# A change to a kernel

A Trainium2 kernel in raw Bass. Each change is traced through the code before it is run; then its result is given, and at the end why.

## The inputs

From the reference program:

~~~python
D_MODEL = 1024
BATCH = 1
SEQ = 128
DEPTH = 2
DEC_BATCH = 1
DEC_SEQ = 512
PAST_LEN = 128
GRID_W = 64
HEAD_DIM = 64
N_DIR = 2
ATT_WIDTH = 3 * D_MODEL // 8
ATT_HEADS = ATT_WIDTH // HEAD_DIM
ATT_KV_HEADS = 2
ATT_GROUP = ATT_HEADS // ATT_KV_HEADS
KV_WIDTH = ATT_KV_HEADS * HEAD_DIM
WINDOW = 128
ATT_BLOCK = 128
ATT_SCALE = HEAD_DIM ** -0.5
ROPE_BASE = 10000.0
SSD_WIDTH = 3 * D_MODEL // 8
SSD_HEADS = SSD_WIDTH // HEAD_DIM
SSD_STATE = 64
SSD_GROUPS = 2
SSD_CONV = 5
SSD_CHUNK = 128
SSD_CONV_CH = SSD_WIDTH + 2 * SSD_GROUPS * SSD_STATE
RWKV_WIDTH = D_MODEL // 4
RWKV_HEADS = RWKV_WIDTH // HEAD_DIM
RWKV_W_RANK = 64
RWKV_A_RANK = 64
RWKV_G_RANK = 128
RWKV_COLS = 3 * RWKV_WIDTH + RWKV_W_RANK + RWKV_A_RANK + RWKV_G_RANK
RWKV_GN_EPS = 64e-5
RWKV_SPLITS = (RWKV_WIDTH, 2 * RWKV_WIDTH, 3 * RWKV_WIDTH, 3 * RWKV_WIDTH + RWKV_W_RANK, 3 * RWKV_WIDTH + RWKV_W_RANK + RWKV_A_RANK)
IN_COLS = sum(IN_SIZES)
DEEPNORM_ALPHA = (2 * DEPTH) ** 0.25
~~~

The reference program's inputs, by name, type and shape:

~~~text
x_prompt: float32 [1, 128, 1024]
x_sample: float32 [1, 512, 1024]
cache_k: float32 [1, 2, 128, 2, 64]
cache_v: float32 [1, 2, 128, 2, 64]
state_ssd: float32 [1, 2, 2, 6, 64, 64]
state_rwkv: float32 [1, 2, 2, 4, 64, 64]
c: float32 [1, 1024]
c_ctx: float32 [1024]
w_mod: float32 [2, 1024, 6144]
b_mod: float32 [2, 6144]
w_in: float32 [2, 1024, 2700]
w_out: float32 [2, 1024, 1024]
attn_sink: float32 [2, 6]
ssd_conv_w: float32 [2, 5, 640]
ssd_conv_b: float32 [2, 640]
ssd_dt_bias: float32 [2, 2, 6]
ssd_a_log: float32 [2, 2, 6]
ssd_d: float32 [2, 6]
ssd_norm_w: float32 [2, 384]
rwkv_mu: float32 [2, 1024]
rwkv_w0: float32 [2, 2, 256]
rwkv_w_up: float32 [2, 2, 64, 256]
rwkv_a0: float32 [2, 2, 256]
rwkv_a_up: float32 [2, 2, 64, 256]
rwkv_g_up: float32 [2, 128, 256]
rwkv_k_k: float32 [2, 256]
rwkv_k_a: float32 [2, 256]
rwkv_r_k: float32 [2, 4, 64]
rwkv_gn_w: float32 [2, 256]
rwkv_gn_b: float32 [2, 256]
ln1_w: float32 [2, 1024]
ln1_b: float32 [2, 1024]
ln2_w: float32 [2, 1024]
ln2_b: float32 [2, 1024]
ffn_w_in: float32 [2, 1024, 5632]
ffn_w_out: float32 [2, 2816, 1024]
~~~

## The kernel

This version passes the check below. Parts that the changes do not touch are left out, as marked.

~~~python
from contextlib import ExitStack
import numpy as np
import concourse.bass as bass
import concourse.mybir as mybir
ALU = mybir.AluOpType
ACT = mybir.ActivationFunctionType
F32 = mybir.dt.float32
F32R = mybir.dt.float32r
AX = mybir.AxisListType
P = 128
D = 1024
KT = D // P
# ... lines 13 to 15 left out
TOK = CTX + LAT
NCH = TOK // P
# ... lines 18 to 33 left out
TQ, TK_, TV, TZ, TX, TB, TC, TR, TKK, TVV, TWA, TG = 0, 3, 4, 5, 8, 11, 12, 13, 15, 17, 19, 20
# ... lines 35 to 73 left out
SCR_SIZE = 11776
# ... lines 75 to 83 left out
SS_ = place(("xb", 2560), ("cs0", 384), ("cs", 1536), ("sp", 1920), ("ea", 768), ("g", 1536), ("cbm", 512),
# ... lines 85 to 92 left out
class Track:
    def __init__(self, eng, own):
        self.eng, self.own_sem, self.count, self.last = eng, own, {}, None
    def sig(self, ins, sem):
        ins.then_inc(sem, 1)
        self.count[id(sem)] = self.count.get(id(sem), 0) + 1
        self.last = (sem, self.count[id(sem)])
    def own(self, ins):
        self.sig(ins, self.own_sem)
    def hold(self):
        self.eng.wait_ge(*self.last)
def build(nc, stream, xin, consts, conds, bmods, vecs, rows, kctx, vctx, lora, gup, ssd0, rwkv0,
          y_out, k_out, v_out, ssd_out, rwkv_out):
    ctx = ExitStack()
    with ctx:
        def sb(name, shape):
            return ctx.enter_context(nc.sbuf_tensor(name, shape, F32))
        def sem(name):
            return ctx.enter_context(nc.semaphore(name))
# ... lines 112 to 120 left out
        scr = at("scr", [P, SCR_SIZE], base)
# ... lines 122 to 124 left out
        mix = at("mix", [P, KT, TOK], wbase)
# ... lines 126 to 151 left out
        def V(name, j=0, n=1):
            return vc[:, VEC[name] + j:VEC[name] + j + n]
# ... lines 154 to 157 left out
        def bank(i, n=512, a=0):
            return ps[:, i, a:a + n]
        def S(where, name, n, a=0):
            a = where[name] + a
            return scr[:, a:a + n]
        def T(t):
            return proj[:, t, 0:TOK]
        def ch(t, c):
            return proj[:, t, P * c:P * c + P]
# ... lines 167 to 175 left out
        s_dve = sem("s_dve")
# ... lines 177 to 194 left out
        s_cen = sem("s_cen")
        s_sq = sem("s_sq")
        s_var = sem("s_var")
        s_std = sem("s_std")
        s_hat = sem("s_hat")
        s_raw = sem("s_raw")
        s_sum = sem("s_sum")
        s_ln = sem("s_ln")
        a_v = sem("a_v")
        a_vt = sem("a_vt")
        a_rot = sem("a_rot")
        a_rope = sem("a_rope")
        a_score = sem("a_score")
        a_max = sem("a_max")
        a_exp = sem("a_exp")
        a_tr = sem("a_tr")
        a_trsb = sem("a_trsb")
        a_pv = sem("a_pv")
        a_nms = sem("a_nms")
        a_es = sem("a_es")
        a_on = sem("a_on")
        a_ot = sem("a_ot")
        a_out = sem("a_out")
        c_conv = sem("c_conv")
        c_silu = sem("c_silu")
        c_dtx = sem("c_dtx")
        c_dte = sem("c_dte")
        c_a = sem("c_a")
        c_cum = sem("c_cum")
        c_ecum = sem("c_ecum")
        c_dtend = sem("c_dtend")
        c_tr = sem("c_tr")
        c_xb = sem("c_xb")
        c_xe = sem("c_xe")
        c_st = sem("c_st")
        c_cs = sem("c_cs")
        c_sp = sem("c_sp")
        c_cb = sem("c_cb")
        c_cbm = sem("c_cbm")
        c_rh = sem("c_rh")
        c_arg = sem("c_arg")
# ... lines 236 to 241 stand in the diff
        c_yf = sem("c_yf")
        c_gate = sem("c_gate")
        c_sq = sem("c_sq")
        c_var = sem("c_var")
        c_std = sem("c_std")
        r_mu = sem("r_mu")
        r_sum = sem("r_sum")
        r_scl = sem("r_scl")
        r_shift = sem("r_shift")
        r_act = sem("r_act")
        r_wps = sem("r_wps")
        r_sig = sem("r_sig")
        r_gps = sem("r_gps")
        r_g = sem("r_g")
        r_ksq = sem("r_ksq")
        r_kps = sem("r_kps")
        r_kstd = sem("r_kstd")
        r_kk = sem("r_kk")
        r_cum = sem("r_cum")
        r_exp = sem("r_exp")
        r_kd = sem("r_kd")
        r_ops = sem("r_ops")
        r_bon = sem("r_bon")
        r_bps = sem("r_bps")
        r_bv = sem("r_bv")
        r_v = sem("r_v")
        r_vt = sem("r_vt")
        r_gmat = sem("r_gmat")
        r_gsb = sem("r_gsb")
        r_lvl = sem("r_lvl")
        r_mt0 = sem("r_mt0")
        r_m0ps = sem("r_m0ps")
        r_m0 = sem("r_m0")
        r_xps = sem("r_xps")
        r_xsb = sem("r_xsb")
        r_mps = sem("r_mps")
        r_msb = sem("r_msb")
        r_tps = sem("r_tps")
        r_tsb = sem("r_tsb")
        r_tkps = sem("r_tkps")
        r_tk = sem("r_tk")
# ... lines 283 to 302 left out
        def barrier(eng, tr, n):
            tr.hold()
# ... lines 305 to 329 left out
        def padded(i):
            return TX <= i < N_IN
# ... lines 332 to 392 left out
        def _(sp):
            sp.dma_start(con[:], consts).then_inc(s_const, 16)
            sp.dma_start(cond[:], conds).then_inc(s_const, 16)
            sp.dma_start(bm[:], bmods).then_inc(s_const, 16)
            for n in range(NS):
                if n == MOD_FIRST // 2:
                    sp.dma_start(xt[:], xin).then_inc(s_x, 16)
                if n >= RING:
                    sp.wait_ge(*used_by[n - RING])
                sp.dma_start(ring[:, n % RING].rearrange("p k n -> p (k n)"), stream[n])\
                  .then_inc(s_slot[n % RING], 16)
            for k in range(KT):
                sp.wait_ge(s_ln, 8 * (2 * DEPTH - 1) + k + 1)
                sp.dma_start(y_out[:, k], xt[:, k]).then_inc(s_y, 16)
            sp.wait_ge(s_y, 16 * KT)
            sp.wait_ge(s_out, 64 * DEPTH)
        @block.tensor
        def _(pe):
            tr = Track(pe, s_pe)
            mm = nc.tensor.matmul
# ... lines 413 to 420 left out
            def tp(out, in_):
                return nc.tensor.transpose(out, in_, C("ident"))
            turned = [0, 0]
            def mod_rows(l, i, b, ks=range(KT)):
                w = take(l, i)
                for k in ks:
                    ins = mm(ps[0:2, b, 0:256], cond[:, k, :], w[:, k, :], start=(k == 0), stop=(k == KT - 1))
                if ks[-1] == KT - 1:
                    tr.sig(ins, s_modps)
            def mod_turn(i):
                first = i < MOD_FIRST
                turned[first] += 1
                pe.wait_ge(s_modrow[first], turned[first])
# ... lines 434 to 449 left out
            def terms(out, a_hi, a_lo, b_hi, b_lo, first, last):
                mm(out, a_hi, b_hi, start=first, stop=False)
                mm(out, a_lo, b_hi, start=False, stop=False)
                return mm(out, a_hi, b_lo, start=False, stop=last)
# ... lines 454 to 474 left out
            def norm(n, last):
# ... lines 476 to 478 left out
                for a, b in HALVES:
                    ins = mm(pair(2)[:, a:b], C("ones"), rstd[:, a:b], start=True, stop=True)
                tr.sig(ins, s_mu)
                for k in range(KT):
                    pe.wait_ge(s_sq, KT * n + k + 1)
                    for a, b in HALVES:
                        ins = mm(pair(3)[:, a:b], C("ones"), t2[:, k % 2, a:b], start=(k == 0),
                                 stop=(k == KT - 1))
                    tr.sig(ins, s_var)
            def attention(l):
                for c in range(NCH):
                    ins = tp(psf[:, P * c:P * c + P], ch(TV, c))
                tr.sig(ins, a_v)
                for t in range(4):
                    if t >= 2:
                        pe.wait_ge(a_rope, 4 * l + t - 1)
                    tr.sig(mm(bank(2 + t % 2), C("perm"), proj[:, TQ + t, CTX:TOK], start=True, stop=True),
# ... lines 496 to 501 left out
                def scores(u):
# ... lines 503 to 509 left out
                    for hh in range(2):
                        r = slice(HD * hh, HD * hh + HD)
                        b = 2 * (u % 2) + hh
                        q = ch(TQ + t, qb)[r]
                        own = kc[r, :] if qb else ch(TK_, 0)[r]
                        ins = mm(ps[:, b, 0:CTX], q, own, start=True, stop=True)
                        if blocks:
                            a = CTX + P * blocks[0]
                            ins = mm(ps[:, b, P:P + P * len(blocks)], q,
                                     proj[r, TK_, a:a + P * len(blocks)], start=True, stop=True)
                    tr.sig(ins, a_score)
                def turn(u):
# ... lines 522 to 527 left out
                    for hh in range(2):
                        for j in range(1 + len(keys(qb))):
                            ins = tp(ps[:, 4 + hh, P * j:P * j + P],
                                     S(SA_, "e", P, 1024 * (u % 2) + 512 * hh + P * j))
                    tr.sig(ins, a_tr)
                def values(u):
# ... lines 534 to 538 left out
                    for hh in range(2):
                        for j in range(1 + len(blocks)):
# ... lines 541 to 544 left out
                            ins = mm(bank(6, HD, P * t + HD * hh),
# ... lines 546 to 548 left out
                def out(qb):
                    pe.wait_ge(a_on, 5 * l + qb + 1)
                    for t in range(ATT_T):
                        ins = tp(bank(4, P, P * t), S(SA_, "osb", P, P * t))
                    tr.sig(ins, a_ot)
                scores(0)
                for u in range(15):
                    if u + 1 < 15:
                        scores(u + 1)
                    if u:
                        mod_turn(MOD_FIRST + u - 1)
                    mod_rows(l, MOD_FIRST + u, 7, range(KT // 2))
                    turn(u)
                    mod_rows(l, MOD_FIRST + u, 7, range(KT // 2, KT))
                    values(u)
                    if u % 3 == 0 and u:
                        out(u // 3 - 1)
                mod_turn(MOD_SLOTS - 2)
                mod_rows(l, MOD_SLOTS - 1, 7)
                out(4)
                mod_turn(MOD_SLOTS - 1)
            def ssd(l):
                pe.wait_ge(s_mod, 2 * l + 2)
                if l + 1 < DEPTH:
                    mod_first(l + 1)
                pe.wait_ge(c_a, l + 1)
                sm = SS_["small"]
                af, ab = scr[:, sm:sm + 30], scr[:, sm + 30:sm + 60]
                mm(bank(4, 30, 0), C("incf"), af, start=True, stop=True)
                mm(bank(4, 30, 30), C("incb"), ab, start=True, stop=True)
                mm(bank(4, 30, 60), C("strb"), af, start=True, stop=True)
                mm(bank(4, 30, 90), C("strf"), ab, start=True, stop=True)
                ins = mm(bank(4, 60, 120), C("ones"), scr[:, sm:sm + 60], start=True, stop=True)
                tr.sig(ins, c_cum)
                for c in range(NCH):
                    if c == 0:
                        pe.wait_ge(c_silu, 5 * l + 5)
                    if c >= 2:
                        pe.wait_ge(c_xb, 5 * l + c - 1)
                    for i, t in enumerate((TX, TX + 1, TX + 2, TB)):
                        ins = tp(bank(c % 2, P, P * i), ch(t, c))
                    tr.sig(ins, c_tr)
# ... lines 591 to 598 stand in the diff
                        r = slice(HD * g, HD * g + HD)
# ... lines 600 to 606 stand in the diff
                        mm(bank(2 + g, 384), C("strb"), S(SS_, "cs", 384, 384 * g), start=True, stop=False)
# ... lines 608 to 624 stand in the diff
                        for d in range(2):
# ... lines 626 to 637 stand in the diff
                        ins = mm(pair(0)[:, a:b], C("ones"), t2[:, t % 2, a:b], start=(t == 0), stop=(t == 2))
                    tr.sig(ins, c_var)
            def states(l, c):
                pe.wait_ge(c_xb, 5 * l + c + 1)
                pe.wait_ge(c_xe, 5 * l + c + 1)
                if c >= 2:
                    pe.wait_ge(c_cs, 5 * l + c - 1)
                for g in range(2):
                    for d in range(2):
                        ins = mm(ps[HD * g:HD * g + HD, 2 + c % 2, 192 * d:192 * d + 192],
                                 S(SS_, "xb", HD, 512 * c + 384 + HD * g),
                                 S(SS_, "xd", 192, 384 * d + 192 * g), start=True, stop=True)
                tr.sig(ins, c_st)
            def rwkv_features(l):
                if l + 1 < DEPTH:
                    pe.wait_ge(s_mod, 2 * l + 3)
                pe.wait_ge(r_act, 2 * l + 2)
                for hp in range(2):
                    if hp:
                        pe.wait_ge(r_g, 2 * l + 1)
                    for a, b in HALVES:
                        ins = mm(pair(2)[:, a:b], gu[:, P * hp:P * hp + P], T(TG)[:, a:b], start=True, stop=True)
                    tr.sig(ins, r_gps)
                    pe.wait_ge(r_ksq, 2 * l + hp + 1)
                    if hp:
                        pe.wait_ge(r_kstd, 2 * l + 1)
                    for a, b in HALVES:
                        ins = mm(pair(3)[:, a:b], C("blk"), t2[:, hp, a:b], start=True, stop=True)
                    tr.sig(ins, r_kps)
                for i, (d, hp) in enumerate(RW_UNITS):
                    for w in range(2):
                        if i:
                            pe.wait_ge(r_sig, 8 * l + 2 * (i - 1) + w + 1)
                        r = slice(HD * w, HD * w + HD)
                        for a, b in HALVES:
                            ins = mm(pair(w)[:, a:b], lo[r, d, P * hp:P * hp + P], T(TWA)[r, a:b],
                                     start=True, stop=True)
                        tr.sig(ins, r_wps)
                for hp in range(2):
                    pe.wait_ge(r_bon, 2 * l + hp + 1)
                    for a, b in HALVES:
                        ins = mm(pair(2 + hp)[:, a:b], C("blk"), T(TWA + hp)[:, a:b], start=True, stop=True)
                    tr.sig(ins, r_bps)
            def rwkv_scan(l):
                for c in range(NCH):
                    for hp in range(2):
                        ins = tp(psf[:, 256 * c + P * hp:256 * c + P * hp + P], ch(TVV + hp, c))
                tr.sig(ins, r_v)
                def products(i, d):
# ... lines 687 to 693 left out
                    for w in range(2):
                        for hp in range(2):
                            for par in range(2):
                                r = slice(HD * par, HD * par + HD)
                                ins = mm(bank(2 * w + par, 256, 256 * hp),
# ... lines 699 to 701 left out
                def level_x(i, j):
                    for d in range(2):
# ... lines 704 to 708 left out
                        for q in range(4):
                            ins = mm(bank(4 + 2 * d, P, P * q), lv_(d)[:, P * q:P * q + P],
                                     S(SR_, "m", P, 512 * d + P * q), start=True, stop=True)
                        tr.sig(ins, r_xps)
                def level_turn(i, j):
                    for d in range(2):
                        pe.wait_ge(r_msb, x_count(l, i, d, j))
                        for q in range(4):
                            ins = tp(bank(5 + 2 * d, P, P * q), S(SR_, "m", P, 512 * d + P * q))
                        tr.sig(ins, r_tps)
                def level_m(i, j):
                    for d in range(2):
# ... lines 721 to 723 left out
                        for q in range(4):
                            x = S(SR_, "x", P, 512 * d + P * q)
                            mt = mt_of(i, d)[:, P * q:P * q + P]
                            if j < 6:
                                ins = mm(bank(5 + 2 * d, P, P * q), mt, x, start=True, stop=True)
                            else:
                                ins = mm(bank(5 + 2 * d, P, P * q), x, mt, start=True, stop=True)
                        tr.sig(ins, r_mps)
                def start_inverse(i):
                    for d in range(2):
# ... lines 734 to 737 left out
                        for q in range(4):
                            ins = tp(bank(5 + 2 * d, P, P * q), mt_of(i, d)[:, P * q:P * q + P])
                        tr.sig(ins, r_m0ps)
                def chain_right(c):
                    pe.wait_ge(r_gsb, 4 * (5 * l + min(c + 2, NCH)))
                    for d in range(2):
                        for w in range(2):
                            for hp in range(2):
                                ins = tp(bank(d, P, 256 * w + P * hp),
# ... lines 747 to 751 left out
                    for par in range(2):
                        r = slice(HD * par, HD * par + HD)
                        for d in range(2):
                            for hp in range(2):
                                o = bank(2 + par, HD, HD * (2 * d + hp))
                                if c:
                                    mm(o, op_blocks(1, d, hp)[r, token_chunk(c, d), 0:P],
                                       s0(d, hp)[r], start=True, stop=False)
                                a = 512 * par + 256 * hp
                                ins = mm(o, gk_of(c, d)[:, a:a + P],
# ... lines 762 to 764 left out
                def chain_solve(c):
# ... lines 766 to 768 left out
                    for par in range(2):
                        for d in range(2):
                            for hp in range(2):
                                k = 4 * par + 2 * d + hp
                                a = 256 * par + P * hp
                                ins = mm(bank(0, HD, HD * k), mt_of(c, d)[:, a:a + P], xs(0, HD, HD * k),
                                         start=True, stop=True)
                    tr.sig(ins, r_ups)
                def chain_state(c):
                    pe.wait_ge(r_nu, 5 * l + c + 1)
                    for par in range(2):
                        for d in range(2):
                            for hp in range(2):
# ... lines 782 to 784 left out
                                mm(o, S(SR_, "tok", HD, a + 256),
                                   VTOK[:, token_chunk(c, d), HD * (2 * hp + par):HD * (2 * hp + par) + HD],
                                   start=True, stop=False)
                                ins = mm(o, S(SR_, "tok", HD, a), xs(1, HD, HD * k), start=False, stop=True)
                    tr.sig(ins, r_sps)
                def chain_out(c, par):
                    r = slice(HD * par, HD * par + HD)
                    for d in range(2):
                        for hp in range(2):
# ... lines 794 to 796 left out
                            if c:
                                mm(o, op_blocks(1, d, hp)[r, token_chunk(c, d), P:2 * P], s0(d, hp)[r],
                                   start=True, stop=False)
                            mm(o, gk_of(c, d)[:, a:a + P],
                               VTOK[:, token_chunk(c, d), HD * (2 * hp + par):HD * (2 * hp + par) + HD],
                               start=(c == 0), stop=False)
                            ins = mm(o, gb_of(c, d)[:, a:a + P], xs(1, HD, HD * k), start=False, stop=True)
# ... lines 804 to 847 left out
                for c in range(NCH):
                    for hp in range(2):
                        ins = tp(chunks(hp)[:, P * c:P * c + P], OTOK[:, c, P * hp:P * hp + P])
# ... lines 851 to 908 left out
        def _(act):
# ... lines 910 to 936 left out
            def modulate(k, e, scale, shift):
# ... lines 938 to 945 left out
                tr.hold()
# ... lines 947 to 1027 left out
            def out(l, qb):
                act.wait_ge(a_ot, 5 * l + qb + 1)
                tr.sig(nc.scalar.copy(mix[:, 0:ATT_T, P * qb:P * qb + P],
                                      bank(4, 384).rearrange("p (t n) -> p t n", t=3)), a_out)
            def ssd(l):
                mod_row(l + 1)
                for t in range(5):
                    act.wait_ge(c_conv, 5 * l + t + 1)
                    cv = S(SS_, "ea", 646, 646 * (t % 2))
                    tr.own(A(T(TX + t)[:, 0:CTX], cv[:, CTX0:CTX0 + CTX], ACT.Silu))
                    tr.sig(A(T(TX + t)[:, CTX:TOK], cv[:, LAT0:LAT0 + LAT], ACT.Silu), c_silu)
# ... lines 1039 to 1042 left out
                sm = SS_["small"]
                act.wait_ge(c_dtx, l + 1)
                tr.own(A(scr[:, sm + 120:sm + 180], scr[:, sm + 120:sm + 180], ACT.Exp))
                tr.sig(A(row[:, 18:30], row[:, 18:30], ACT.Exp), c_dte)
                act.wait_ge(c_cum, l + 1)
                tr.own(A(S(SS_, "small", 120, 240), bank(4, 120), ACT.Exp))
                tr.sig(A(S(SS_, "small", 60, 360), bank(4, 60, 120), ACT.Exp, scale=float(D)), c_ecum)
                def added(c):
                    act.wait_ge(c_st, 5 * l + c + 1)
                    tr.sig(nc.scalar.copy(S(SS_, "cs0", 384, 384 * c), bank(2 + c % 2, 384)), c_cs)
                for c in range(NCH):
                    act.wait_ge(c_tr, 5 * l + c + 1)
                    tr.sig(nc.scalar.copy(S(SS_, "xb", 512, 512 * c), bank(c % 2)), c_xb)
# ... lines 1056 to 1058 left out
                for c in range(NCH):
# ... lines 1060 to 1062 left out
                    tr.sig(A(S(SS_, "ea", 768).rearrange("p (g n) -> p g n", g=2), ps[:, 2:4, 0:384],
                             ACT.Exp), c_ea)
                for t in range(3):
# ... lines 1066 to 1068 left out
                    tr.sig(A(t2[:, t % 2], mix[:, 3 + t], ACT.Square), c_sq)
                act.wait_ge(c_var, 3 * l + 3)
                tr.sig(A(rstd[:], pair(0), ACT.Sqrt, bias=C("eps", 1), scale=D / 384.0), c_std)
            def rwkv_features(l):
# ... lines 1073 to 1081 left out
                for hp in range(2):
                    act.wait_ge(r_gps, 2 * l + hp + 1)
                    tr.sig(nc.scalar.copy(mix[:, 6 + hp], pair(2)), r_g)
                    act.wait_ge(r_kps, 2 * l + hp + 1)
                    tr.sig(A(t2[:, hp], pair(3), ACT.Sqrt, bias=C("eps", 1, 1)), r_kstd)
                for i, (d, hp) in enumerate(RW_UNITS):
                    for w, name in enumerate(("w0", "a0")):
                        act.wait_ge(r_wps, 8 * l + 2 * i + w + 1)
                        tr.sig(A(S(ST_, "sw" if w == 0 else "sa", TOK, TOK * i), pair(w), ACT.Sigmoid,
                                 bias=V(name, i)), r_sig)
# ... lines 1092 to 1126 left out
            for l in range(DEPTH):
# ... lines 1128 to 1147 left out
                for k in range(KT):
                    tr.sig(nc.scalar.copy(xh[:, k], mix[:, k]), s_hhigh)
# ... lines 1150 to 1192 left out
        def _(dve):
# ... lines 1194 to 1199 left out
            def own(ins):
                tr.own(ins)
                tr.hold()
# ... lines 1203 to 1205 left out
            def modulation(l, a, b):
                first = a == 0
                dve.wait_ge(s_modt, MOD_SLOTS * l + (MOD_FIRST if first else MOD_SLOTS))
                own(v.tensor_tensor(mod[:, a:b, :], bank(7, 2 * (b - a), MOD_AT + 2 * a).rearrange("p (t c) -> p t c", c=2),
                                    bm[:, l, a:b].unsqueeze(2).broadcast_to([P, b - a, 2]), ALU.add))
                s = (8, 16) if first else (32, 40)
                tr.sig(v.tensor_scalar(mod[:, s[0]:s[1], :], mod[:, s[0]:s[1], :], 1.0, None, ALU.add), s_mod)
# ... lines 1213 to 1221 left out
            def residual(group, first, k):
# ... lines 1223 to 1225 left out
                tr.sig(v.scalar_tensor_tensor(xt[:, k], xt[:, k], ALPHA, t2[:, k % 2], ALU.mult, ALU.add), s_res)
                if k:
                    tr.hold()
                    ins = v.tensor_tensor(rstd[:], xt[:, 0] if k == 1 else rstd[:], xt[:, k], ALU.add)
# ... lines 1230 to 1233 left out
            def norm(group, w, b, h_event):
                if h_event is not None:
                    sh, sc = (24, 32) if group % 2 == 0 else (0, 8)
                    for j, name in enumerate((w, b)):
                        tr.own(v.tensor_tensor(both[:, j], mod[:, sc:sc + KT],
                                               V(name, 0, KT).unsqueeze(2).broadcast_to([P, KT, 2]), ALU.mult))
                    tr.hold()
                    tr.own(v.tensor_tensor(both[:, 1], both[:, 1], mod[:, sh:sh + KT], ALU.add))
# ... lines 1242 to 1252 left out
            def attention(l):
                for t in range(4):
# ... lines 1255 to 1259 left out
                    tr.sig(v.tensor_tensor(x, x, rot, ALU.add), a_rope)
                own(v.tensor_scalar(row[:, 30:36], row[:, 0:6], -1.0, None, ALU.mult))
                def maxima(u):
# ... lines 1263 to 1266 left out
                    if qb:
# ... lines 1268 to 1270 left out
                        for there, at, name in ((n > 0, P, "bprev"), (n < 3, nk - P, "bnext")):
                            if there:
                                o = ps[:, b:b + 2, at:at + P]
                                own(v.tensor_tensor(o, o, C(name).unsqueeze(1).broadcast_to([P, 2, P]), ALU.add))
# ... lines 1275 to 1278 left out
                    if t == 2:
                        k = 6 * qb
                        tr.hold()
                        tr.sig(v.tensor_tensor(S(SA_, "nms", 6, k), S(SA_, "nm", 6, k), row[:, 0:6], ALU.add), a_nms)
                def normalise(qb):
                    k = 6 * qb
                    dve.wait_ge(a_es, 5 * l + qb + 1)
                    own(v.tensor_tensor(S(SA_, "den", 6, k), S(SA_, "sum", 6, k), S(SA_, "es", 6, k), ALU.add))
# ... lines 1287 to 1302 left out
            def ssd(l):
                for t in range(5):
                    cv = S(SS_, "ea", 642, 646 * (t % 2) + 2)
                    if t >= 2:
                        dve.wait_ge(c_silu, 5 * l + t - 1)
                    x = proj[:, TX + t]
                    own(v.tensor_scalar(cv, x[:, 0:642], V("convw", t), V("convb", t), ALU.mult, ALU.add))
                    for k in range(1, CONV):
                        ins = v.scalar_tensor_tensor(cv, x[:, k:k + 642], V("convw", 5 * k + t), cv,
                                                     ALU.mult, ALU.add)
# ... lines 1313 to 1315 left out
                sm = SS_["small"]
                def X(a, n=60):
                    return scr[:, sm + a:sm + a + n]
                x, e, dt_, z, q = X(60), X(120), X(180), X(420), X(480)
                x5 = x.rearrange("p (c n) -> p c n", c=NCH)
                own(v.tensor_tensor(x5, dtr[:], row[:, 6:18].unsqueeze(1).broadcast_to([P, NCH, 12]), ALU.add))
                tr.sig(v.scalar_tensor_tensor(e, x, -1.0, x, ALU.mult, ALU.min), c_dtx)
                own(v.tensor_scalar(x, x, 0.0, None, ALU.max))
                dve.wait_ge(c_dte, l + 1)
                own(v.tensor_scalar(z, e, 2.0, None, ALU.add))
                own(v.reciprocal(z, z))
                own(v.tensor_tensor(e, e, z, ALU.mult))
                own(v.tensor_tensor(z, e, e, ALU.mult))
                own(v.tensor_scalar(q, z, 1.0 / 17, None, ALU.mult))
                for c in (15, 13, 11, 9, 7, 5, 3):
                    own(v.scalar_tensor_tensor(q, q, 1.0 / c, z, ALU.add, ALU.mult))
                own(v.scalar_tensor_tensor(q, q, 1.0, e, ALU.add, ALU.mult))
                own(v.scalar_tensor_tensor(dt_, q, 2.0, x, ALU.mult, ALU.add))
                d5 = dt_.rearrange("p (c n) -> p c n", c=NCH)
                for d in range(2):
                    ins = v.scalar_tensor_tensor(scr[:, sm + 30 * d:sm + 30 * d + 30].rearrange("p (c n) -> p c n", c=NCH),
                                                 d5[:, :, 6 * d:6 * d + 6], -1.0,
                                                 row[:, 18 + 6 * d:24 + 6 * d].unsqueeze(1).broadcast_to([P, NCH, 6]),
                                                 ALU.mult, ALU.mult)
                    if d == 0:
                        tr.own(ins)
                tr.sig(ins, c_a)
                dve.wait_ge(c_ecum, l + 1)
                for d in range(2):
                    ins = v.tensor_tensor(X(540 + 30 * d, 30).rearrange("p (c n) -> p c n", c=NCH),
                                          d5[:, :, 6 * d:6 * d + 6],
                                          X(300 + 30 * d, 30).rearrange("p (c n) -> p c n", c=NCH), ALU.mult)
                    if d == 0:
                        tr.own(ins)
                tr.sig(ins, c_dtend)
                for g in range(2):
                    own(v.tensor_copy(scr[HD * g:HD * g + HD, sm + 600:sm + 630].rearrange("p (a n) -> p a n", n=3),
                                      scr[HD * g:HD * g + HD, sm + 360:sm + 420]
                                      .rearrange("p (a n) -> p a n", n=6)[:, :, 3 * g:3 * g + 3]))
                dve.wait_ge(c_cs, 5 * l + 5)
                dve.wait_ge(s_init, 32 * (l + 1))
                for step in range(3):
                    for d in range(2):
                        c = 1 + step if d == 0 else 4 - step
                        nxt = c + 1 if d == 0 else c - 1
                        old = S(SS_, "sp", 192, 960 * d + 192 * c).rearrange("p (h n) -> p h n", h=3)
                        new = S(SS_, "sp", 192, 960 * d + 192 * nxt)
                        own(v.tensor_tensor(new.rearrange("p (h n) -> p h n", h=3), old,
                                            X(600 + 15 * d + 3 * c, 3).unsqueeze(2).broadcast_to([P, 3, HD]),
# ... lines 1365 to 1380 stand in the diff
                    for d in range(2):
                        for g in range(2):
                            ins = v.tensor_tensor(
                                S(SS_, "g", 384, 768 * d + 384 * g).rearrange("p (h n) -> p h n", h=3),
                                S(SS_, "ea", 384, 384 * g).rearrange("p (h n) -> p h n", h=3),
                                cbm[:, g, d].unsqueeze(1).broadcast_to([P, 3, P]), ALU.mult)
# ... lines 1387 to 1396 stand in the diff
                            for g in range(2):
                                tr.own(v.tensor_tensor(t1[:, g], bank(5 + g, 192, 192 * d)
                                                       .rearrange("p (h n) -> p h n", h=3),
# ... lines 1400 to 1415 stand in the diff
                dve.wait_ge(c_std, l + 1)
                own(v.reciprocal(rstd[:], rstd[:]))
                for t in range(3):
                    own(v.scalar_tensor_tensor(mix[:, 3 + t], mix[:, 3 + t], V("normw", t), rstd[:],
                                               ALU.mult, ALU.mult))
            def rwkv_features(l):
                tr.own(v.tensor_scalar(mus[:, 8:16], V("mu", 0, 8), 0.5, None, ALU.mult))
                tr.own(v.tensor_scalar(mus[:, 16:18], V("ka", 0, 2), -1.0, 1.0, ALU.mult, ALU.add))
                tr.sig(v.tensor_scalar(mus[:, 0:8], V("mu", 0, 8), -1.0, 1.0, ALU.mult, ALU.add), r_mu)
                tr.hold()
                for t in range(8):
                    dve.wait_ge(r_sum, 8 * l + t + 1)
                    dve.wait_ge(r_scl, 8 * l + t + 1)
                    a = 642 * (t % 2)
                    for i, (o, n, f) in enumerate(((0, CTX, 0), (CTX, LAT, LAT0 - CTX0))):
                        ins = v.scalar_tensor_tensor(T(TR + t)[:, o:o + n], S(ST_, "sw", n, a + f),
                                                     mus[:, 8 + t:9 + t], S(ST_, "kk", n, a + f),
                                                     ALU.mult, ALU.add)
                        if i == 0:
                            tr.own(ins)
                    tr.sig(ins, r_shift)
                tr.hold()
                kk = S(ST_, "kk", 1280).rearrange("p (a n) -> p a n", a=2)
                for hp in range(2):
                    own(v.tensor_scalar(kk[:, hp], T(TKK + hp), V("kk", hp), None, ALU.mult))
                    tr.sig(v.tensor_tensor(t2[:, hp], kk[:, hp], kk[:, hp], ALU.mult), r_ksq)
                for hp in range(2):
                    dve.wait_ge(r_kstd, 2 * l + hp + 1)
                    own(v.reciprocal(t2[:, hp], t2[:, hp]))
                    tr.sig(v.tensor_tensor(kk[:, hp], kk[:, hp], t2[:, hp], ALU.mult), r_kk)
                for u, (hp, d) in enumerate((hp, d) for hp in range(2) for d in range(2)):
                    i = 2 * d + hp
                    dve.wait_ge(r_sig, 8 * l + 8)
                    if u:
                        dve.wait_ge(r_exp, 4 * l + u)
                    L, t1, tt2 = S(ST_, "l", TOK), S(ST_, "t1", TOK), rawh[:, 0]
                    sw = S(ST_, "sw", TOK, TOK * i)
                    if d == 0:
                        own(v.tensor_tensor_scan(L, C("reset", TOK), sw, 0.0, ALU.mult, ALU.add))
                    else:
                        own(v.tensor_tensor_scan(L[:, ::-1], C("reset", TOK), sw[:, ::-1], 0.0, ALU.mult, ALU.add))
                    L5, t15 = (x.rearrange("p (c n) -> p c n", c=NCH) for x in (L, t1))
# ... lines 1458 to 1469 left out
                    if d == 1:
# ... lines 1471 to 1473 left out
                        own(v.tensor_tensor(kd0, kd0, kd1, ALU.add))
                        tr.sig(v.scalar_tensor_tensor(T(TWA + hp), kd0, V("rk", hp), T(TR + hp),
# ... lines 1476 to 1479 left out
            def rwkv_scan(l):
                own(v.memset(OTOK, 0.0))
                sx, s0x = S(SR_, "s", 256), S(SR_, "s0", 256)
                def masked(i, d):
                    n = 10 * l + 2 * i + d
                    for w, of in enumerate((gb_of, gk_of)):
                        dve.wait_ge(r_gmat, 2 * n + w + 1)
                        tr.sig(v.tensor_tensor(
                            of(i, d).rearrange("p (q n) -> p q n", q=4),
                            ps[:, 2 * w:2 * w + 2, :].rearrange("p b (h n) -> p (b h) n", h=2),
                            C("gmf" if d == 0 else "gmb", 256).unsqueeze(1).broadcast_to([P, 4, 256]),
                            ALU.mult), r_gsb)
# ... lines 1492 to 1506 left out
                def new_state(c):
                    dve.wait_ge(r_sps, 5 * l + c + 1)
                    if c:
                        own(v.tensor_tensor(sx, s0x, bank(1, 256), ALU.add))
# ... lines 1511 to 1521 left out
                def add_out(c):
                    dve.wait_ge(r_ops2, 5 * l + c + 1)
                    for d in range(2):
                        o = OTOK[:, token_chunk(c, d)].rearrange("p (h a n) -> p a h n", h=2, a=2)
                        for par in range(2):
                            ins = v.tensor_tensor(o[:, par], o[:, par],
                                                  bank(2 + par, P, P * d).rearrange("p (h n) -> p h n", h=2),
                                                  ALU.add)
# ... lines 1530 to 1532 left out
                masked(0, 0)
                masked(0, 1)
                for i in range(NCH + 1):
# ... lines 1536 to 1555 left out
                    if ahead:
                        masked(i + 1, 0)
                    if inv:
                        level(i, 5)
                    if ahead:
                        masked(i + 1, 1)
                    if inv:
                        level(i, 6)
                tr.hold()
                o20 = OTOK.rearrange("p c (h n) -> p (c h) n", h=4)
                mu, var = S(SR_, "small", 20), S(SR_, "small", 20, 20)
                own(v.tensor_reduce(mu, o20, AX.X, ALU.add))
# ... lines 1568 to 1570 left out
                tr.sig(v.tensor_reduce(var, S(SR_, "gb", 1280).rearrange("p (a n) -> p a n", a=20), AX.X, ALU.add),
# ... lines 1572 to 1576 left out
                for hp in range(2):
                    y = S(SR_, "gb", TOK, TOK * hp)
                    own(v.tensor_scalar(y, chunks(hp), V("gnw", hp), V("gnb", hp), ALU.mult, ALU.add))
                    own(v.tensor_tensor(y, y, T(TWA + hp), ALU.add))
                    own(v.tensor_tensor(mix[:, 6 + hp], mix[:, 6 + hp], y, ALU.mult))
# ... lines 1582 to 1587 left out
            for l in range(DEPTH):
# ... lines 1589 to 1604 left out
                for k in range(KT):
                    input_low(k, (3 * l + 1) * KT + k, mix[:, k])
# ... lines 1607 to 1625 left out
                        dve.wait_ge(s_hid_high, e + 1)
                        tr.sig(v.tensor_tensor(xl[:, hid_at(i, k)], T(k), xh[:, hid_at(i, k)], ALU.subtract),
                               s_hid)
                        if i and k == KT:
                            residual(2 * l + 1, N_DENSE * l + D_DOWN, 2 * i - 2)
                            residual(2 * l + 1, N_DENSE * l + D_DOWN, 2 * i - 1)
                        if k in split_after and (i or split_after[k] > 1):
                            split_low(q0 + DOWN_PARTS * i + split_after[k])
                q0 += DOWN_PAIRS * DOWN_PARTS
                if l + 1 < DEPTH:
                    split_low(q0 + 1)
                residual(2 * l + 1, N_DENSE * l + D_DOWN, 6)
                residual(2 * l + 1, N_DENSE * l + D_DOWN, 7)
                norm(2 * l + 1, "ln2w", "ln2b", (3 * l + 3) * KT if l + 1 < DEPTH else None)
                bar()
        @block.gpsimd
        def _(pool):
            tr = Track(pool, s_pool)
            nbar = [0]
            g_ = nc.gpsimd
            def bar():
                barrier(pool, tr, nbar[0])
                nbar[0] += 1
            def own(ins):
                tr.own(ins)
                tr.hold()
            def small_loads(l):
                for dst, src in ((vc[:], vecs), (row[:, 0:NROW], rows), (kc[:], kctx), (vcx[:], vctx), (lo[:], lora),
                                 (gu[:], gup)):
                    pool.dma_start(dst, src[l]).then_inc(s_small, 16)
                pool.dma_start(init_rw[:], rwkv0[l]).then_inc(s_small, 16)
            def pads():
                for a in (0, CTX0 + CTX, LAT0 + LAT):
                    own(g_.memset(proj[:, TX:N_IN, a:a + 2], 0.0))
            def ssd(l):
                sm = SS_["small"]
                pool.dma_start(S(SS_, "sp", 192, 192 * 1), ssd0[l, :, 0]).then_inc(s_init, 16)
                pool.dma_start(S(SS_, "sp", 192, 960 + 192 * 4), ssd0[l, :, 1]).then_inc(s_init, 16)
                pool.wait_ge(c_dtend, l + 1)
                for c in range(NCH):
                    pool.wait_ge(c_xb, 5 * l + c + 1)
# ... lines 1667 to 1673 stand in the diff
                        pool.wait_ge(c_arg, 5 * l + c)
                    for d, name in enumerate(("incf", "incb")):
                        ins = g_.tensor_tensor(S(SS_, "cs", 768, 768 * d).rearrange("p (h n) -> p h n", h=6),
                                               C(name).unsqueeze(1).broadcast_to([P, 6, P]),
                                               scr[:, sm + 30 * d + 6 * c:sm + 30 * d + 6 * c + 6]
                                               .unsqueeze(2).broadcast_to([P, 6, P]), ALU.mult)
# ... lines 1680 to 1685 stand in the diff
                        pool.wait_ge(c_y, 5 * l + c)
                    scaled_x(l, c, None, c_xd)
                pool.wait_ge(c_cs, 5 * l + 1)
                pool.dma_start(ssd_out[l], S(SS_, "cs0", 384)).then_inc(s_out, 16)
            def scaled_x(l, c, at, sig):
                sm = SS_["small"]
                for d in range(2):
                    a = sm + (180 + 12 * c + 6 * d if at is None else at + 30 * d + 6 * c)
                    ins = g_.tensor_tensor(S(SS_, "xd", 384, 384 * d).rearrange("p (h n) -> p h n", h=6),
                                           S(SS_, "xb", 384, 512 * c).rearrange("p (h n) -> p h n", h=6),
                                           scr[:, a:a + 6].unsqueeze(2).broadcast_to([P, 6, HD]), ALU.mult)
                    if d == 0:
                        tr.own(ins)
                tr.sig(ins, sig)
            def rwkv_features(l):
                for t in range(8):
                    if t >= 2:
                        pool.wait_ge(r_shift, 8 * l + t - 1)
                    tr.sig(g_.tensor_tensor(S(ST_, "sw", 642, 642 * (t % 2)), proj[:, TR + t, 1:643],
                                            proj[:, TR + t, 3:645], ALU.add), r_sum)
                pool.wait_ge(r_kk, 2 * l + 2)
                for u, (hp, d) in enumerate((hp, d) for hp in range(2) for d in range(2)):
                    i = 2 * d + hp
                    kd, sa = S(ST_, "kd", TOK, TOK * d), S(ST_, "sa", TOK, TOK * i)
                    if u == 0:
                        pool.wait_ge(r_sig, 8 * l + 8)
                    if u >= 2:
                        pool.wait_ge(r_bon, 2 * l + 1)
                    own(g_.tensor_scalar(kd, sa, V("ka", hp), mus[:, 16 + hp:17 + hp], ALU.mult, ALU.add))
                    tr.sig(g_.tensor_tensor(kd, kd, T(TKK + hp), ALU.mult), r_kd)
                    tr.hold()
                    tr.sig(g_.tensor_tensor(sa, sa, S(ST_, "kk", TOK, TOK * hp), ALU.mult), r_kd)
            def rwkv_scan(l):
                for i in range(NCH):
                    for j in range(7):
                        for d in range(2):
                            if j == 0:
                                pool.wait_ge(r_gsb, 4 * (NCH * l + i) + 2 * d + 1)
                            if j == 0 and i:
                                pool.wait_ge(r_xps, x_count(l, i - 1, d, 6))
                            if j >= 2:
# ... lines 1727 to 1731 left out
                            if j == 0:
                                tr.hold()
# ... lines 1734 to 1736 left out
                                tr.hold()
# ... lines 1738 to 1740 left out
            def norm(group, w, b, modulated):
                for k in range(KT):
# ... lines 1743 to 1745 left out
                    tr.sig(g_.tensor_scalar(xt[:, k], xt[:, k], V(w, k), V(b, k), ALU.mult, ALU.add), s_ln)
# ... lines 1747 to 1870 left out
~~~

## The check

Each version is built for the chip and then run in the instruction-level simulator with its race detector on. The run must end, and the outputs must be finite and agree with the reference within bounds. A version can fail by a data race, a semaphore race, a deadlock, NaN or inf, wrong values, a read of memory that it has not written, or a refusal by the build. The simulator fills memory that was never written with NaN and refuses most reads of bytes that still belong to an earlier tile. The race detector takes semaphore waits and drains, with what follows from them, as order. Queue order serves between TensorE's matmuls and transposes, except in the row-tile case below; on another engine it does not order a compute instruction's write after an earlier compute instruction's read, whatever the distance. It also counts as data races, when nothing orders them, two engines on one PSUM bank and 32-partition quadrant, reads included; two matmuls from different row tiles of one tiling mode into one bank and quadrant; and two Pool instructions in which different Q7 cores both read or both write the same 16 partitions, the cores being counted from each operand's start partition. A wait on an engine's compute instruction covers its earlier compute instructions. Most reads of SBUF or PSUM bytes last written under another tensor's name are refused, padding included.

## Change 1, to the kernel above

~~~diff
--- before.py
+++ after.py
@@ -236,6 +236,7 @@
         c_ea = sem("c_ea")
         c_g = sem("c_g")
         c_xd = sem("c_xd")
+        c_off = sem("c_off")
         c_y = sem("c_y")
         c_ytok = sem("c_ytok")
         c_yt = sem("c_yt")
@@ -591,8 +592,7 @@
                     if c:
                         states(l, c - 1)
                 states(l, NCH - 1)
-                for c in range(NCH):
-                    pe.wait_ge(c_xb, 5 * l + 5)
+                def within(c):
                     if c:
                         pe.wait_ge(c_cbm, 5 * l + c)
                     for g in range(2):
@@ -600,7 +600,6 @@
                         ins = mm(bank(g, P), ch(TB, c)[r], ch(TC, c)[r], start=True, stop=True)
                     tr.sig(ins, c_cb)
                     pe.wait_ge(c_rh, 5 * l + c + 1)
-                    pe.wait_ge(c_cs, 5 * l + 5)
                     if c:
                         pe.wait_ge(c_ea, 5 * l + c)
                     for g in range(2):
@@ -608,17 +607,31 @@
                         ins = mm(bank(2 + g, 384), C("strf"), S(SS_, "cs", 384, 768 + 384 * g),
                                  start=False, stop=True)
                     tr.sig(ins, c_arg)
-                    if c == 1:
-                        pe.wait_ge(c_sp, l + 1)
-                    pe.wait_ge(c_ecum, l + 1)
+                def turned(c):
+                    pe.wait_ge(c_ytok, 5 * l + c + 1)
                     if c:
-                        pe.wait_ge(c_ytok, 5 * l + c)
+                        pe.wait_ge(c_yf, 5 * l + c)
+                    for t in range(3):
+                        ins = tp(bank(7, P, P * t), S(SS_, "y", P, P * t))
+                    tr.sig(ins, c_yt)
+                pe.wait_ge(c_xb, 5 * l + 5)
+                pe.wait_ge(c_cs, 5 * l + 5)
+                pe.wait_ge(c_ecum, l + 1)
+                within(0)
+                for c in range(NCH):
+                    if c + 1 < NCH:
+                        within(c + 1)
+                    if c:
+                        turned(c - 1)
+                        if c == 1:
+                            pe.wait_ge(c_sp, l + 1)
                         for g in range(2):
                             r = slice(HD * g, HD * g + HD)
                             for d in range(2):
-                                mm(bank(5 + g, 192, 192 * d), ch(TC, c)[r],
-                                   scr[r, SS_["sp"] + 960 * d + 192 * c:SS_["sp"] + 960 * d + 192 * c + 192],
-                                   start=True, stop=True)
+                                a = SS_["sp"] + 960 * d + 192 * c
+                                ins = mm(bank(5 + g, 192, 192 * d), ch(TC, c)[r], scr[r, a:a + 192],
+                                         start=True, stop=True)
+                        tr.sig(ins, c_off)
                     pe.wait_ge(c_g, 5 * l + c + 1)
                     pe.wait_ge(c_xd, 5 * l + c + 1)
                     for hh in range(SSD_H):
@@ -626,12 +639,7 @@
                             ins = mm(bank(4, HD, HD * hh), S(SS_, "g", P, 768 * d + P * hh),
                                      S(SS_, "xd", HD, 384 * d + HD * hh), start=(d == 0), stop=(d == 1))
                     tr.sig(ins, c_y)
-                    pe.wait_ge(c_ytok, 5 * l + c + 1)
-                    if c:
-                        pe.wait_ge(c_yf, 5 * l + c)
-                    for t in range(3):
-                        ins = tp(bank(7, P, P * t), S(SS_, "y", P, P * t))
-                    tr.sig(ins, c_yt)
+                turned(NCH - 1)
                 for t in range(3):
                     pe.wait_ge(c_sq, 3 * l + t + 1)
                     for a, b in HALVES:
@@ -1365,16 +1373,26 @@
                                             ALU.mult))
                         own(v.tensor_tensor(new, new, S(SS_, "cs0", 192, 384 * c + 192 * d), ALU.add))
                 tr.sig(v.tensor_copy(X(630, 1), X(600, 1)), c_sp)
-                for c in range(NCH):
+                cbm = S(SS_, "cbm", 512).rearrange("p (g d n) -> p g d n", g=2, d=2)
+                def masked(c):
                     dve.wait_ge(c_cb, 5 * l + c + 1)
-                    cbm = S(SS_, "cbm", 512).rearrange("p (g d n) -> p g d n", g=2, d=2)
                     for d, name in enumerate(("incf", "incb")):
                         ins = v.tensor_tensor(cbm[:, :, d], ps[:, 0:2, 0:P],
                                               C(name).unsqueeze(1).broadcast_to([P, 2, P]), ALU.mult)
                         if d == 0:
                             tr.own(ins)
                     tr.sig(ins, c_cbm)
-                    tr.hold()
+                def finish(c):
+                    dve.wait_ge(c_yt, 5 * l + c + 1)
+                    for t in range(3):
+                        ins = v.scalar_tensor_tensor(mix[:, 3 + t, P * c:P * c + P], ch(TX + t, c), V("d", t),
+                                                     bank(7, P, P * t), ALU.mult, ALU.add)
+                        if t < 2:
+                            tr.own(ins)
+                    tr.sig(ins, c_yf)
+                masked(0)
+                for c in range(NCH):
+                    dve.wait_ge(c_cbm, 5 * l + c + 1)
                     dve.wait_ge(c_ea, 5 * l + c + 1)
                     if c:
                         dve.wait_ge(c_y, 5 * l + c)
@@ -1387,10 +1405,13 @@
                             if d == 0 or g == 0:
                                 tr.own(ins)
                     tr.sig(ins, c_g)
-                    dve.wait_ge(c_y, 5 * l + c + 1)
+                    if c + 1 < NCH:
+                        tr.hold()
+                        masked(c + 1)
                     y = S(SS_, "y", 384)
                     if c:
-                        dve.wait_ge(c_yt, 5 * l + c)
+                        finish(c - 1)
+                        dve.wait_ge(c_off, 4 * l + c)
                         for d in range(2):
                             t1 = S(SS_, "t1", 384, 384 * d).rearrange("p (g h n) -> p g h n", g=2, h=3)
                             ec = X(240 + 30 * d + 6 * c, 6).rearrange("p (g h) -> p g h", g=2)
@@ -1400,16 +1421,12 @@
                                                        ec[:, g].unsqueeze(2).broadcast_to([P, 3, HD]), ALU.mult))
                         tr.hold()
                         own(v.tensor_tensor(y, S(SS_, "t1", 384), S(SS_, "t1", 384, 384), ALU.add))
+                        dve.wait_ge(c_y, 5 * l + c + 1)
                         tr.sig(v.tensor_tensor(y, y, bank(4, 384), ALU.add), c_ytok)
                     else:
+                        dve.wait_ge(c_y, 5 * l + c + 1)
                         tr.sig(v.tensor_copy(y, bank(4, 384)), c_ytok)
-                    dve.wait_ge(c_yt, 5 * l + c + 1)
-                    for t in range(3):
-                        ins = v.scalar_tensor_tensor(mix[:, 3 + t, P * c:P * c + P], ch(TX + t, c), V("d", t),
-                                                     bank(7, P, P * t), ALU.mult, ALU.add)
-                        if t < 2:
-                            tr.own(ins)
-                    tr.sig(ins, c_yf)
+                finish(NCH - 1)
                 tr.hold()
                 for t in range(3):
                     tr.sig(v.tensor_tensor(mix[:, 3 + t], mix[:, 3 + t], T(TZ + t), ALU.mult), c_gate)
@@ -1667,7 +1684,7 @@
                     if c:
                         pool.wait_ge(c_st, 5 * l + c)
                     scaled_x(l, c, 540, c_xe)
-                for c in range(NCH):
+                def decays(c):
                     if c == 0:
                         pool.wait_ge(c_sp, l + 1)
                     else:
@@ -1680,6 +1697,10 @@
                         if d == 0:
                             tr.own(ins)
                     tr.sig(ins, c_rh)
+                decays(0)
+                for c in range(NCH):
+                    if c + 1 < NCH:
+                        decays(c + 1)
                     if c == 0:
                         pool.wait_ge(c_st, 5 * l + 5)
                     else:
~~~

### Trace

**Step 1. Hunks in order.**
- New semaphore `c_off`.
- PE: the chunk loop head becomes `within(c)`; its `c_xb` wait leaves the loop.
- PE: the `c_cs` wait leaves `within`.
- PE: `turned(c)` holds the transposes into bank 7. `c_xb`, `c_cs` and `c_ecum` waits are hoisted. The loop is skewed: `within(c + 1)`, `turned(c - 1)`, cross-chunk matmuls into banks 5 and 6 with `c_off`, then y into bank 4.
- PE: the transposes leave the loop tail; `turned(NCH - 1)` follows it.
- DVE: `masked(c)` (banks 0, 1 to `cbm`) and `finish(c)` (bank 7 to `mix`); a `c_cbm` wait replaces the hold.
- DVE: after `c_g`, hold and `masked(c + 1)`; then `finish(c - 1)` and the `c_off` wait, with the `c_y` wait moved later.
- Pool: `decays(c)` writes `cs`, issued one chunk ahead of `scaled_x`.

**Step 2. Names.** PE already has `turned = [0, 0]`, used by `mod_turn`. Does the new function break it? `def turned(c)` sits inside `ssd(l)`, so it is local there. `mod_turn` is defined outside and closes over the outer list. The printed `ssd` indexes no `turned[...]`. `masked` in DVE's `rwkv_scan` is likewise a separate local. `cbm` is assigned before `masked(0)` and is still visible to the `g` products.

**Step 3. Counts of `c_off`.** PE signals only under `if c:`, so c = 1..4 gives four increments per layer. DVE waits for `4 * l + c`: 1..4 in layer 0 and 5..8 in layer 1. These match. `ins` is the last of four matmuls over two row groups; the Trainium skill's TensorE page says matmuls complete in program order, so the one increment covers all four.

**Step 4. First trips, layer 0, for a cycle.** PE `within(0)`: cb(0), `c_cb`=1, waits `c_rh`≥1. Pool's `decays(0)` waits `c_sp`≥1, which DVE gives before `masked(0)`. Then `c_arg`=1. PE `within(1)` waits `c_cbm`≥1, met by `masked(0)`; then `c_cb`=2. It waits `c_rh`≥2: `decays(1)` waits `c_arg`≥1, met. It waits `c_ea`≥1, the exponential of chunk 0, then `c_arg`=2.
DVE c=0: `c_g`=1, `masked(1)` waits `c_cb`≥2, met before PE needs anything later. PE then waits `c_g`≥1 and `c_xd`≥1; Pool's `scaled_x(0)` follows `decays(1)`. `c_y`=1 lets DVE write y, `c_ytok`=1.

**Step 5. Trip c=1.** PE `within(2)` waits `c_cbm`≥2 (`masked(1)`), `c_rh`≥3 (`decays(2)`, needing `c_arg`≥2) and `c_ea`≥2. The second exponential needs `c_arg`≥2, and a wait on `c_g`≥1 would also be satisfied. `turned(0)` has `c_ytok`≥1 and gives `c_yt`=1. Off matmuls give `c_off`=1. PE waits `c_g`≥2 and `c_xd`≥2; `scaled_x(1)` waits `c_y`≥1. DVE: g(1), `c_g`=2, `masked(2)` on `c_cb`≥3 from `within(2)`, `finish(0)` on `c_yt`≥1, `c_off`≥1, `c_y`≥2, `c_ytok`=2. No cycle.

**Step 6. Middle and last trips.** At c=3, `within(4)` waits `c_cbm`≥4, from `masked(3)` at DVE's c=2, which needs `c_cb`≥4 from `within(3)` at PE's c=2. Its `c_ea`≥4 needs at most g(2), already released by `c_y`≥2. At c=4 there is no further `within`, `masked` or `decays`. `turned(3)`, off(4), y(4), `turned(4)` run; `finish(3)` precedes `c_ytok`=5 and `finish(4)` gives `c_yf`=5. `turned(4)` waits `c_yf`≥4, met by `finish(3)`. The sequence ends.

**Step 7. PSUM reuse.**
- Banks 0/1: cb(c+1) overwrites what `masked(c)` reads; `within` waits `c_cbm` for it. Before chunk 0, `c_xb`≥5 covers ACT's copies.
- Banks 2/3: `c_ea` guards reuse and the hoisted `c_cs`≥5 covers the state copies.
- Bank 4: y(c) follows `turned(c - 1)`, whose `c_ytok`≥c wait is after DVE's bank 4 read. For chunk 0, `c_ecum` covers ACT.
- Banks 5/6: the old explicit `c_ytok` wait is gone. Does off(2) overwrite while DVE multiplies chunk 1? `turned(1)` precedes it and waits `c_ytok`≥2, signalled after all the `t1` products. Ordered.
- Bank 7: `turned(c)` waits `c_yf`≥c.

Different row tiles use separate banks: `bank(g, P)` and `bank(5 + g, ...)`. Within each bank the row group stays the same.

**Step 8. SBUF reuse on DVE.** `masked(c + 1)` overwrites `cbm` just read by g(c). DVE queue order would not serve; `tr.hold()` on `c_g` stands between. g(c) reads `cbm` after `dve.wait_ge(c_cbm, 5 * l + c + 1)`, which also covers the d=0 write. g(c) overwrites `g` after `c_y`≥c. `y` is overwritten after `finish(c - 1)` waited `c_yt`≥c, so PE's reads are finished. `t1` was last read by an `own` add, which holds. The final `tr.hold()` on `c_yf` covers all `mix` pieces before the gate.

**Step 9. SBUF reuse across Pool, PE and ACT.** `decays(c + 1)` overwrites `cs` after `c_arg`≥c+1, so arg(c) has been read. `cs0` chunks 1..4 lie over `cs` (384 + 1536 = 1920 = 5 × 384), and chunk 0's decay waits `c_sp`, after the scan. `xd` is rewritten after `c_y`.
`ea` is the delicate one. Formerly `c_arg`≥c+1 implied g(c-1) was complete through PE's `c_g` wait; now arg(c) may precede it. ACT's guard is in lines 1060 to 1062, which are left out. What stands there is not printed, so this remains the residual risk. Three lines have room for a `c_arg` wait plus a conditional one, but that is no proof.

**Step 10. Operands and values.** The slice `scr[r, a:a + 192]` is the old expression renamed. off(1) waits `c_sp`. DVE reads `X(240)` values behind its earlier `c_ecum` wait. Accumulation in bank 4 is contiguous per head as before.

**Step 11. Weighing.** No printed line yields a cycle, an unguarded bank or a wrong count. The riskiest new access visible is off(c) into banks 5 and 6 without its own wait; `pe.wait_ge(c_ytok, 5 * l + c + 1)` inside `turned(c - 1)` closes it. The unseen ACT guard on `ea` could turn this into a data race, but no printed line shows that. The forecast is a pass.

Verdict before the run: it passes the check (chance of passing: 88 in 100).

### Result

The version passed the check.

## Why change 1 passed

A near version failed with a data race:

~~~text
RaceCondition: Single-core race (core 0)
READ(scr_51) without proper synchronization with prior op WRITE(scr_51) which is DVE instruction #188, but this READ is only synchronized with DVE instructions through #187.
Prior Instruction I-17969 : DVE TensorTensor wait:S[c_cb]>=2 out=[dt.float32@scr_51_set+8704:[[11776, 128], [256, 2], [1, 128]]] in=[dt.float32@ps_set:[[4096, 128], [512, 2], [1, 128]], dt.float32@con_set+512:[[4356, 128], [0, 2], [1, 128]]] op=AluOpType.mult  update:S[s_dve]++1
[cut]
~~~

From that version to this one:

~~~diff
--- before.py
+++ after.py
@@ -1392,6 +1392,6 @@
                     tr.sig(ins, c_yf)
                 masked(0)
-                tr.hold()
                 for c in range(NCH):
+                    dve.wait_ge(c_cbm, 5 * l + c + 1)
                     dve.wait_ge(c_ea, 5 * l + c + 1)
                     if c:
~~~

The easiest break is `cbm` between two DVE instructions one trip apart. `masked(c + 1)` now runs in trip c, after that trip's g products, and the g products that read `cbm` run in trip c + 1. In this version `dve.wait_ge(c_cbm, 5 * l + c + 1)` heads each trip; `c_cbm` is raised by the second multiply of `masked`, and a wait on an engine's compute instruction covers its earlier compute instructions.

The near version had one `tr.hold()` after `masked(0)`, outside the loop, which ordered trip 0. From trip 1 on, the holds on the `t1` products and their sum come after `masked(c + 1)` and so order the next trip's read, but trip 0 takes the `else` branch, which has no hold, so trip 1 was left unordered. The message names a multiply with `wait:S[c_cb]>=2`, `update:S[s_dve]++1` and its output in `scr_51`: that is the d = 0 write of `masked(1)` in layer 0. The reader is not named, but is likely the first g product of trip 1. Its waits `c_ea` and `c_y` do not follow from that write: PE's `within(1)` waits only for `c_cbm` 1, and `c_y` 1 comes from chunk 0.

The kernel before the change held straight after each mask. The rule, from the message and the stated check, is that DVE queue order does not serve; the VectorE page likewise denies that the DRAIN makes a same-engine read-after-write safe. The near version was not run on a chip.

The trace in hindsight. The forecast was right. Step 8 decided it: it names the `c_cbm` wait at the loop head and notes that it "also covers the d=0 write", the exact write in the near version's message. Recounted: `c_off` reaches 4 in layer 0 and 8 in layer 1; off(2) follows `turned(1)`, which waits `c_ytok` 2; `cs0` and `cs` together are 384 + 1536 = 1920 columns.

Step 9 rested on left-out lines for ACT's guard on `ea`; the pass settles for the simulator that no race arises there. Step 11 ranked banks 5 and 6 as the riskiest new access, while the near run shows `cbm` to be at least as easy to break.

To carry over. When a producer on VectorE is moved one trip ahead of its reader on the same engine, check that in every trip, not only the first, a wait or an explicit drain that covers the producer's last write stands before the read.
